# A change to a kernel

A Trainium2 kernel in raw Bass. Each change is traced through the code before it is run; then its result is given, and at the end why.

## The inputs

From the reference program:

~~~python
D_MODEL = 2048
BATCH = 1
SEQ = 512
DEPTH = 1
MIX_W = D_MODEL
ATT_W = MIX_W // 2
HEAD_DIM = 128
N_ATT_HEADS = ATT_W // HEAD_DIM
CONV_W = MIX_W // 4
CONV_TAPS = 3
POOL_W = MIX_W - ATT_W - CONV_W
POOL_WINDOWS = (2, 4, 8, 16)
POOL_GROUP = POOL_W // len(POOL_WINDOWS)
Q_BLOCK = 128
LN_EPS = 1e-5
DEEPNORM_ALPHA = (2 * DEPTH) ** 0.25
DEEPNORM_BETA = (8 * DEPTH) ** -0.25
IN_WIDTHS = (ATT_W, ATT_W, ATT_W, ATT_W, N_ATT_HEADS,
             CONV_W, CONV_W, CONV_W, CONV_W, POOL_W, POOL_W)
IN_W = sum(IN_WIDTHS)
IN_SPLITS = tuple(sum(IN_WIDTHS[:i + 1]) for i in range(len(IN_WIDTHS) - 1))
CHUNK = 64
D_MIX = D_MODEL
ATTN_WIDTH = D_MIX // 2
SSD_WIDTH = D_MIX - ATTN_WIDTH
ATTN_HEAD_DIM = 128
ATTN_Q_HEADS = ATTN_WIDTH // ATTN_HEAD_DIM
ATTN_KV_HEADS = 2
ROPE_THETA = 500000.0
ROPE_PARTIAL_DIV = 4
IDX_HEADS = 16
IDX_HEAD_DIM = 64
IDX_TOPK_MAX = 256
SSD_HEAD_DIM = 64
SSD_HEADS = SSD_WIDTH // SSD_HEAD_DIM
SSD_GROUPS = 4
SSD_STATE = 128
SSD_CONV = 4
def setup_inputs(seed=0):
    out = dict(first_inputs(seed))
    for name, value in second_inputs(seed + 1).items():
        if name != "x":
            out[name + "_2"] = value
    return out
def setup_inputs(seed=0):
    import zlib
    import numpy as np
    out = dict(_drawn_inputs(seed))
    spreads = {}
    factors = {'pool_scale': 4.027, 'conv_b_2': 8.0, 'd_skip_2': 2.692, 'ln_b_2': 5.569}
    for name, (base, spread) in spreads.items():
        noise = np.random.default_rng([zlib.crc32(name.encode()), seed]).standard_normal(out[name].shape)
        drawn = base * np.exp(spread * noise) if base else spread * noise
        out[name] = __import__('jax').numpy.asarray(drawn.astype(out[name].dtype))
    for name, factor in factors.items():
        out[name] = (out[name] * factor).astype(out[name].dtype)
    return out
~~~

## The kernel

This version passes the check below. Parts that the changes do not touch are left out, as marked.

~~~python
from contextlib import ExitStack, contextmanager
import concourse.bass as bass
from concourse import mybir
import numpy as np
P = 128
S = 512
D = 2048
QB = S // P
KT = D // P
UNIT = 1024
UK = UNIT // P
HEADS = 8
# ... lines 13 to 23 left out
T_CONV = T_HEAD1 + 4 * HEADS
T_POOL = T_CONV + 4 * 4
T_BACK1 = T_POOL + 2 * 4
T_MISC = T_BACK1 + 16
T_SSD = T_MISC + 1
T_IDX = T_SSD + 6 * GROUPS
T_KV = T_IDX + 8
T_HEAD2 = T_KV + 4
T_BACK2 = T_HEAD2 + 2 * HEADS
# ... lines 33 to 45 stand in the diff
    def __init__(self, eng, sem):
        self.eng, self.sem, self.n, self.off = eng, sem, 0, 0
    def __call__(self, ins):
        ins.then_inc(self.sem, 1)
        self.n += 1
        self.eng.wait_ge(self.sem, self.off + self.n)
# ... lines 52 to 62 left out
def tile_at(first, n, i=0, per=0):
    return (first + n) // 2 + i * (per // 2), (first + n) % 2
BACK_ORDER = [list(range(12)) + [15, 14, 13, 12], list(range(8, 16)) + list(range(8))]
def block_kernel(nc, x_t, x_rows, w_fg, stream, params, pool_w, ln1, ln2, rope_idx, rope_qk, out):
    fp32, fp32r = mybir.dt.float32, mybir.dt.float32r
    ACT, ALU, AX = mybir.ActivationFunctionType, mybir.AluOpType, mybir.AxisListType.X
    MULT, ADD, SUB, MIN, MAX = ALU.mult, ALU.add, ALU.subtract, ALU.min, ALU.max
    h_rows = nc.dram_tensor("h_rows", [S, D], fp32, kind="Internal").ap()
    with ExitStack() as ctx:
        def sb(name, shape, dt=fp32):
            return ctx.enter_context(nc.sbuf_tensor(name, shape, dt))
        def sem(name):
            return ctx.enter_context(nc.semaphore(name))
        planes_hi = sb("planes_hi", [P, KT, S], fp32r)
        planes_lo = sb("planes_lo", [P, KT, S], fp32r)
        feats = sb("feats", [P, KT, S])
        raw = sb("raw", [P, 4, UNIT])
        w_hi = sb("w_hi", [P, 4, UNIT], fp32r)
        w_lo = sb("w_lo", [P, 4, UNIT], fp32r)
        kT = sb("kT", [P, 2, S])
        vN = sb("vN", [P, 2, QB, P])
        qT = sb("qT", [P, S])
        vT = sb("vT", [P, S])
# ... lines 86 to 89 left out
        bias = sb("bias", [P, QB, S])
# ... lines 91 to 93 left out
        rope_q = sb("rope_q", [P, 2, S])
# ... lines 95 to 98 left out
        par = sb("par", [P, NPAR])
# ... lines 100 to 105 left out
        chunk_decay = sb("chunk_decay", [P, QB, 16])
# ... lines 107 to 111 left out
        rstd = sb("rstd", [P, QB, 2])
        top8 = sb("top8", [P, QB, 8])
        ea = sb("ea", [SSD_HEADS, 1])
        sqrt_table = sb("sqrt_table", [P, 1])
        causal = rope_q[:, 1, :]
        cum_row = rope_q[0:SSD_HEADS, 0, :]
# ... lines 118 to 123 stand in the diff
        fg_raw = vN[:, 0, 0, :].rearrange("p (k c) -> p k c", k=KT)
# ... lines 125 to 130 stand in the diff
        Z = [[probsT[:, 0, :], probsT[:, 1, :]], [feats[:, 4, :], feats[:, 5, :]]]
        LB = [tmp[:, :], probsT[:, 2, :]]
        EB = [probsT[:, 3, :], qT[:, :]]
        QI = [probs[:, 0, :], probs[:, 1, :], probs[:, 2, :], probs[:, 3, :], probsT[:, 0, :], probsT[:, 1, :],
              feats[:, 0, :], feats[:, 1, :]]
        RELU = [[tmp, qT, vT], [gT, probsT[:, 2, :], probsT[:, 3, :]]]
        banks = [ctx.enter_context(nc.psum_tensor(f"bank{i}", [P, S], fp32)) for i in range(8)]
# ... lines 138 to 143 stand in the diff
        acc_taken = sem("acc_taken")
        x_loaded = [sem(f"x_loaded{c}") for c in range(len(X_CUTS))]
        fg_loaded, fg_zeroed = sem("fg_loaded"), sem("fg_zeroed")
        first_hi, first_ready = sem("first_hi"), sem("first_ready")
        par_loaded, poolw_loaded = sem("par_loaded"), sem("poolw_loaded")
        rope_i_loaded, rope_q_loaded = sem("rope_i_loaded"), sem("rope_q_loaded")
        consts, waits_passed = sem("consts"), sem("waits_passed")
        plane_hi, planes_ready = sem("plane_hi"), sem("planes_ready")
        act_steps, dve_steps, pool_steps = sem("act_steps"), sem("dve_steps"), sem("pool_steps")
        fg_turn = sem("fg_turn")
        cum_ready, cum_turned = sem("cum_ready"), sem("cum_turned")
        cum_row_ready, cum_spread = sem("cum_row_ready"), sem("cum_spread")
        scores_done, logits_ready = sem("scores_done"), sem("logits_ready")
        probs_ready, probs_scaled = sem("probs_ready"), sem("probs_scaled")
        probs_turned, probsT_ready, pv_done = sem("probs_turned"), sem("probsT_ready"), sem("pv_done")
        gate_exp, feat_done = sem("gate_exp"), sem("feat_done")
        v_turned, v_ready = sem("v_turned"), sem("v_ready")
        pool_in, pool_done = sem("pool_in"), sem("pool_done")
        resid_loaded = [sem("resid_loaded0"), sem("resid_loaded1")]
        ln_loaded, rows_taken = sem("ln_loaded"), sem("rows_taken")
        var_ready, root_ready, rstd_ready = sem("var_ready"), sem("root_ready"), sem("rstd_ready")
# ... lines 165 to 170 stand in the diff
        relu_done = sem("relu_done")
        keys_found, keys_taken = sem("keys_found"), sem("keys_taken")
        k_roped, q_roped = sem("k_roped"), sem("q_roped")
        conv_done, silu_exp, silu_done = sem("conv_done"), sem("silu_exp"), sem("silu_done")
        ssd_mm, ssd_vec, ssd_exp = sem("ssd_mm"), sem("ssd_vec"), sem("ssd_exp")
# ... lines 176 to 178 left out
        def _(sp):
# ... lines 180 to 182 left out
            def load_x(c):
                k0, k1 = X_CUTS[c]
                sp.dma_start(feats[:, k0:k1, :], x_t[:, k0:k1, :]).then_inc(x_loaded[c], 16)
            sp.dma_start(fg_raw, w_fg).then_inc(fg_loaded, 16)
# ... lines 187 to 195 left out
            sp.wait_ge(first_ready, 2)
            load(1, 2)
            sp.wait_ge(first_ready, 3)
            load(1, 3)
            with sp.Fori(2, ROUNDS) as m:
# ... lines 201 to 207 stand in the diff
            def select(ap, op, fill, base, pattern, mult):
                step(nc.gpsimd.affine_select(out=ap, in_=ap, compare_op=op, fill=fill, base=base,
                                             pattern=pattern, channel_multiplier=mult))
            nc.gpsimd.memset(w_hi[:, 0:2, :].bitcast(fp32), 0.0).then_inc(fg_zeroed, 1)
# ... lines 212 to 221 left out
            def low_part(m, s):
                pool.wait_ge(hi_ready, 4 * m + s - 3)
                nc.gpsimd.tensor_sub(w_lo[:, s, :], raw[:, s, :], w_hi[:, s, :].bitcast(fp32)).then_inc(lo_ready, 1)
            def low_parts(start, end):
# ... lines 226 to 247 stand in the diff
                return nc.tensor.matmul(o, a, b, start=start, stop=stop)
            def turn(o, a):
                k = a.shape[0]
                return nc.tensor.transpose(o, a, ident[0:k, 0:k])
            def project_first():
                pe.wait_ge(first_ready, 2)
                for e in range(KT):
# ... lines 255 to 257 left out
                    pe.wait_ge(planes_ready, e + 1)
                    hi, lo = w_hi[:, 2 + u, P * k:P * k + P], w_lo[:, 2 + u, P * k:P * k + P]
                    mm(M[:, :], fg_w[:, e, :], planes_hi[:, e, :], e == 0, False)
                    fg_last = mm(M[:, :], fg_w[:, e, :], planes_lo[:, e, :], False, e == KT - 1)
                    if k == UK - 1:
                        fg_last.then_inc(unit_used, 1)
                    mm(ACC[1][:, :], hi, planes_hi[:, e, :], e == 0, False)
                    mm(ACC[1][:, :], hi, planes_lo[:, e, :], False, False)
                    last = mm(ACC[1][:, :], lo, planes_hi[:, e, :], False, e == KT - 1)
                last.then_inc(unit_used, 2)
            def project(tile, acc_before, planes_cut=None, between=None):
                m, p = tile
                if acc_before is not None:
                    pe.wait_ge(acc_taken, acc_before)
                for u in range(2):
                    s = 2 * p + u
                    pe.wait_ge(lo_ready, 4 * m + s - 3)
                    for k in range(UK):
                        e = u * UK + k
                        if planes_cut is not None:
                            pe.wait_ge(planes_ready, planes_cut(e))
                        hi, lo = w_hi[:, s, P * k:P * k + P], w_lo[:, s, P * k:P * k + P]
                        mm(ACC[p][:, :], hi, planes_hi[:, e, :], e == 0, False)
                        mm(ACC[p][:, :], hi, planes_lo[:, e, :], False, False)
                        last = mm(ACC[p][:, :], lo, planes_hi[:, e, :], False, e == KT - 1)
# ... lines 283 to 288 stand in the diff
                    mm(B[i][:, 0:n], qT[:, P * i:n], kT[:, g, 0:n]).then_inc(scores_done, 1)
            def head_turn(a):
                for i in range(QB):
                    pe.wait_ge(probs_scaled, 4 * a + i + 1)
                    for j in range(i + 1):
                        last = turn(B[j][:, P * i:P * i + P], probs[:, i, P * j:P * j + P])
                last.then_inc(probs_turned, 1)
            def head_pv(a, g, dst=O):
                pe.wait_ge(probsT_ready, a + 1)
                for j in range(QB):
                    last = mm(dst[:, P * j:S], vN[:, g, j, :], probsT[:, j, P * j:S], j == 0, j == QB - 1)
                last.then_inc(pv_done, 1)
            def turn_v(dst, src):
                for j in range(QB):
                    last = turn(dst[:, P * j:P * j + P], src[:, P * j:P * j + P])
                last.then_inc(v_turned, 1)
            def turn_and_spread(h):
                pe.wait_ge(acc_taken, T_HEAD1 + 4 * h + 3)
# ... lines 307 to 310 left out
                mm(O[:, :], ones[0:HEADS, :], cum_row[0:HEADS, :]).then_inc(cum_spread, 1)
            def attn_start1(a):
                pe.wait_ge(acc_taken, T_HEAD1 + 4 * a + 2)
# ... lines 314 to 349 left out
            def pool_window(g):
                pe.wait_ge(pool_in, 4 - g)
                mm(O[:, :], poolw[:, g, :], tmp[:, :]).then_inc(pool_done, 1)
# ... lines 353 to 363 left out
            def project_back(blk, first, after_unit, after_row_block):
                for db in range(4):
                    if db >= 2:
                        pe.wait_ge(rows_taken, 16 * blk + 4 * (db - 1))
                    for q in range(4 if db < 3 else 2):
                        m, p = tile_at(first, 4 * db + q)
                        for u in range(2):
                            s = 2 * p + u
                            pe.wait_ge(lo_ready, 4 * m + s - 3)
                            for k in range(2):
                                n = 4 * q + 2 * u + k
                                if db == 0:
                                    pe.wait_ge(planes_ready, (16 if blk == 0 else 48) + n + 1)
                                for r in range(QB):
                                    last = back_products(blk, db, n, s, k, r)
                            last.then_inc(unit_used, 1)
                            if db == 0 and 2 * q + u in after_unit:
                                after_unit[2 * q + u]()
                for r in range(QB):
                    for v in range(4):
                        m, p = tile_at(first, 14 + v // 2)
                        s = 2 * p + v % 2
                        if r == 0:
                            pe.wait_ge(lo_ready, 4 * m + s - 3)
                        for k in range(2):
                            last = back_products(blk, 3, 8 + 2 * v + k, s, k, r)
                        if r == QB - 1:
                            last.then_inc(unit_used, 1)
                        elif v == 3:
                            last.then_inc(rows_summed, 1)
# ... lines 394 to 416 stand in the diff
                for k, src in enumerate(srcs):
                    for i in range(QB):
# ... lines 419 to 424 stand in the diff
                pe.wait_ge(idx_roped, t + 1)
                for i in range(1, QB):
# ... lines 427 to 429 left out
                    for half in range(2):
# ... lines 431 to 433 left out
                        mm(SCORES[half][i - 1][:, 0:n], QI[t][lanes, P * i:n], k_idx[lanes, 0:n]).then_inc(idx_scored, 1)
            def ssd_tile(n):
                project(tile_at(T_SSD, n), T_SSD + n - SK - 1)
            def ssd_turn(g):
                xbc = XBC[g % 2]
                pe.wait_ge(silu_done, 6 * g + 4)
                for c in range(QB):
                    chunk = slice(P * c, P * c + P)
                    last = mm(B[0][:, chunk], xbc[:, 0, chunk], xbc[:, 1, chunk])
                last.then_inc(ssd_mm, 1)
                for src, dst in ((0, B[3]), (2, O), (3, M)):
# ... lines 445 to 449 left out
                    last.then_inc(ssd_mm, 1)
            def ssd_states(g):
                pe.wait_ge(ssd_vec, VEC_STEPS * g + 3)
                for c in range(QB - 1):
                    dst = (B[3] if c < 2 else O)[:, 256 * (c % 2):256 * (c % 2) + 256]
                    last = mm(dst, vT[:, P * c:P * c + P], states[:, c, :])
                last.then_inc(ssd_mm, 1)
            def ssd_spread(g, r):
                pe.wait_ge(ssd_vec, VEC_STEPS * g + (4, 6, 10, 13)[r])
                mm([M, O][r % 2][:, :], ones[0:SSD_HEADS, :], gT[0:SSD_HEADS, :]).then_inc(ssd_mm, 1)
            def ssd_head(g, r):
# ... lines 461 to 463 left out
                for c in range(QB):
                    chunk = slice(P * c, P * c + P)
                    last = mm(dst[lanes, chunk], xdt[:, c, 64 * r:64 * r + 64], L[:, chunk], True, c == 0)
                    if c:
                        last = mm(dst[lanes, chunk], states[:, c, 64 * r:64 * r + 64], E[:, chunk], False, True)
                last.then_inc(ssd_mm, 1)
            def ssd_squares(g):
                pe.wait_ge(ssd_vec, VEC_STEPS * g + 17)
                mm(M[:, :], ones[:, :], LB[0], True, False)
# ... lines 473 to 479 stand in the diff
                    ssd_turn(g)
                ssd_tile(6 * it + 1)
                if g < 0:
                    prepare()
                else:
# ... lines 485 to 491 stand in the diff
                    ssd_head(g, 0)
                    ssd_spread(g, 2)
                ssd_tile(6 * it + 4)
# ... lines 495 to 511 left out
            pe.wait_ge(acc_taken, T_KV + 4 - SK)
# ... lines 513 to 534 left out
        def _(act):
            step = Steps(act, act_steps)
            def signal(ins, s, value):
                ins.then_inc(s, 1)
                act.wait_ge(s, value)
# ... lines 540 to 546 left out
            def turn_round(tile, end=False):
                m, p = tile
                if not end:
                    for u in range(2):
                        round_unit(m + 1, 2 * p + u)
# ... lines 552 to 557 left out
            def head_exps(a):
                for i in range(QB):
                    n = P * (i + 1)
                    act.wait_ge(logits_ready, 4 * a + i + 1)
                    signal(nc.scalar.activation(probs[:, i, 0:n], probs[:, i, 0:n], ACT.Exp, bias=nmax[:, i:i + 1],
                                                scale=-1.0, accum_out=rowsum[:, i:i + 1]),
                           probs_ready, 4 * a + i + 1)
# ... lines 565 to 623 left out
            for n in range(4):
                for k, dst in enumerate((gT[:, :], padded[:, 16:16 + S])):
                    t = tile_at(T_POOL, 2 * n + k)
                    if 2 * n + k < 7:
                        turn_round(t)
                    if k == 0:
                        act.wait_ge(feat_done, HEADS + 4 + n)
# ... lines 631 to 637 stand in the diff
                    if n == KT - 1:
                        turn_round(tile_at(first, 0))
                        turn_round(tile_at(first, 1))
                        act.wait_ge(feat_done, 16 * (blk + 1))
                    cut_hi(BACK_ORDER[blk][n], 16 + 32 * blk + n + 1)
                    if n in after_cut:
                        after_cut[n]()
                def load_resid(db):
                    act.dma_start(resid[db % 2][:, :, :],
# ... lines 647 to 657 stand in the diff
                        load_resid(db + 1)
                    for q in ((2, 3), range(4), range(4), (0, 1))[db]:
                        t = tile_at(first, 4 * db + q)
                        turn_round(t, end=t[0] + 1 >= ROUNDS)
                step(nc.scalar.activation(sqrt_table[:, :], ones[:, 0:1], ACT.Sqrt))
                def root(r):
# ... lines 664 to 703 stand in the diff
            turn_round(tile_at(T_MISC, 0))
            take(tile_at(T_MISC, 0), gT[:, :], T_MISC - SK + 1)
            R = [probs[0:SSD_HEADS, k, :] for k in range(4)]
# ... lines 707 to 713 left out
            def ssd_tile(it, k):
                n = 6 * it + k
                t = tile_at(T_SSD, n)
                turn_round(t)
                if k == 0 and it >= 2:
                    ssd_root(it - 2)
                if it == GROUPS:
                    if k == 0:
                        act.wait_ge(feat_done, 16 + 2 * (it - 1))
                    take(t, QI[k], T_SSD - SK + n + 1)
                    return
                if k < 4:
                    if 4 * it + k:
                        act.wait_ge(conv_done, 4 * it + k)
                    take(t, padded[:, 16:16 + S], T_SSD - SK + n + 1)
                    act.wait_ge(conv_done, 4 * it + k + 1)
                    src = XBC[it % 2][:, k, :]
                else:
                    if it >= 2:
# ... lines 733 to 739 stand in the diff
                signal(nc.scalar.activation(gate[:, :], src, ACT.Exp, scale=-1.0), silu_exp, n + 1)
            def ssd_exps(g, r):
# ... lines 742 to 750 left out
            def relu_scores(t):
                for i in range(1, QB):
                    for half in range(2):
# ... lines 754 to 758 left out
                        signal(nc.scalar.activation(RELU[half][i - 1][:, 0:w], SCORES[half][i - 1][:, 0:w], ACT.Relu),
                               relu_done, n)
            for it in range(GROUPS + 1):
# ... lines 762 to 768 stand in the diff
            t = tile_at(T_IDX, 6)
            turn_round(t)
# ... lines 771 to 794 left out
            with step.loop(1, HEADS, 0) as h:
# ... lines 796 to 799 left out
                take(t, tmp[:, :], T_HEAD2 - SK + 2 * h + 1)
                t = tile_at(T_HEAD2, 1, h, 2)
                turn_round(t)
# ... lines 803 to 809 stand in the diff
            step = Steps(dve, dve_steps)
            def signal(ins, s, value):
                ins.then_inc(s, 1)
                dve.wait_ge(s, value)
# ... lines 814 to 817 left out
            def col(name, i=0):
                return par[:, at(PC[name] + i)]
# ... lines 820 to 822 left out
            def cut_lo(k, value):
                dve.wait_ge(plane_hi, value)
# ... lines 825 to 932 left out
            for n, g in enumerate((3, 2, 1, 0)):
# ... lines 934 to 937 left out
                dve.wait_ge(acc_taken, T_POOL + 2 * n + 2)
# ... lines 939 to 945 left out
                step(V.tensor_mul(tmp[:, 0:w - 1], src[:, 16:16 + w - 1], par[:, PC["inv_count"]:PC["inv_count"] + w - 1]))
# ... lines 947 to 953 left out
            def back_and_norm(blk, first):
                def take_rows(db, r):
                    signal(stt(feats[:, 4 * r + db, :], resid[db % 2][:, r, :], ALPHA, BACK_SETS[blk][db % 2][r][:, :],
                               MULT, ADD), rows_taken, 16 * blk + 4 * db + r + 1)
                    step(V.bn_stats(stats[:, r, db, :], feats[:, 4 * r + db, :]))
                def scales(r):
                    n = 4 * blk + r + 1
                    dve.wait_ge(root_ready, n)
                    step(V.reciprocal(rstd[:, r, 0:1], rstd[:, r, 0:1]))
                    signal(V.tensor_scalar(rstd[:, r, 1:2], mv[:, r, 0:1], rstd[:, r, 0:1], -1.0, MULT, MULT),
# ... lines 964 to 1004 stand in the diff
                waited()
                step(V.stream_shuffle(scratch[0:lanes, :], src[0:lanes, :], mask))
                step(V.tensor_mul(scratch[0:lanes, :], scratch[0:lanes, :], table[0:lanes, 1, :]))
                step(V.tensor_mul(dst[0:lanes, :], src[0:lanes, :], table[0:lanes, 0, :]))
                ins = V.tensor_add(dst[0:lanes, :], dst[0:lanes, :], scratch[0:lanes, :])
# ... lines 1010 to 1015 left out
            R = [probs[0:SSD_HEADS, k, :] for k in range(4)]
            dve.wait_ge(acc_taken, T_MISC - SK + 1)
            step(V.tensor_copy(R[0], gT[64:80, :]))
            step(V.tensor_scalar(R[0], R[0], par[0:SSD_HEADS, PC["dt_bias"]:PC["dt_bias"] + 1], None, ADD))
# ... lines 1020 to 1030 left out
            for c in range(QB):
                chunk, end = slice(P * c, P * c + P), P * c + P - 1
                ins = V.tensor_scalar(R[1][:, chunk], cumT[:, chunk], -1.0, cumT[:, end:end + 1], MULT, ADD)
# ... lines 1034 to 1040 left out
            for k, dst in enumerate((cumN, dtN, wN, ecumN, widxN)):
                ins = V.tensor_copy(dst[:, :, :], M[:, 64 * k:64 * k + 64].rearrange("p (c h) -> p c h", c=QB))
                if k < 4:
# ... lines 1044 to 1051 stand in the diff
                if it == GROUPS:
                    rope(QI[k], QI[k], P, rope_i, swap8, idx_roped, k + 1, padded[:, 16:16 + S])
                    return
                if k < 4:
# ... lines 1056 to 1058 left out
                    for c in (2, 1, 0):
                        ins = stt(dst, padded[:, 13 + c:13 + c + S], col("conv_w2", 4 * ch + c), dst, MULT, ADD)
# ... lines 1061 to 1095 left out
            def operands(g, r, value):
                dve.wait_ge(ssd_exp, EXP_STEPS * g + 2 * r + 2)
                L, E = LB[r % 2], EB[r % 2]
# ... lines 1099 to 1112 left out
            def ssd_gated(g):
                dve.wait_ge(ssd_mm, MM_STEPS * g + 13)
                for t in range(2):
# ... lines 1116 to 1118 left out
                    ins = V.tensor_mul(sq, z, z)
# ... lines 1120 to 1128 left out
            for it in range(GROUPS + 1):
# ... lines 1130 to 1134 left out
                if it >= 2:
                    ssd_normed(it - 2)
                if it >= 1:
# ... lines 1138 to 1144 stand in the diff
                    dve.wait_ge(ssd_mm, MM_STEPS * g + 6)
                    pick_row(g, 1, 6)
                    segments(g, 0, 7)
# ... lines 1148 to 1153 left out
                if it == 1:
                    dve.wait_ge(rope_i_loaded, 16)
# ... lines 1156 to 1161 stand in the diff
                    segments(g, 2, 12)
                    operands(g, 1, 13)
                silu_tile(6 * it + 3)
# ... lines 1165 to 1173 left out
            def sum_scores(t):
                for i in range(1, QB):
                    for half in range(2):
# ... lines 1177 to 1180 left out
                        if t == 0 and half == 0:
                            ins = V.tensor_scalar(bias[:, i, 0:w], relu, wi, None, MULT)
                        else:
                            ins = stt(bias[:, i, 0:w], relu, wi, bias[:, i, 0:w], MULT, ADD)
                        signal(ins, idx_summed, n)
            def rope_q_idx(t):
                dve.wait_ge(acc_taken, T_IDX - SK + t + 1)
# ... lines 1188 to 1241 left out
    half = rot // 2
# ... lines 1243 to 1261 left out
def kernel(**inputs):
# ... lines 1263 to 1288 left out
    par = np.zeros((P, NPAR), np.float32)
    def put(name, x):
        par[:x.shape[0], PC[name]:PC[name] + x.shape[1]] = x
    put("b_f", a["b_f"][0][:, None])
    put("conv_w", a["conv_w"][0].reshape(3, 4, P).transpose(2, 1, 0).reshape(P, 12))
    put("pool_scale", a["pool_scale"][0].reshape(4, P).T)
    put("conv_w2", np.stack([a["conv_w_2"][0][:, c:c + P] for c in xbc_tiles]).transpose(2, 0, 1).reshape(P, 64))
    put("conv_b2", np.stack([a["conv_b_2"][0][c:c + P] for c in xbc_tiles]).T)
    put("dt_bias", a["dt_bias_2"][0][:, None])
# ... lines 1298 to 1303 stand in the diff
        "x_t": np.ascontiguousarray(x.T.reshape(KT, P, S).transpose(1, 0, 2)),
        "x_rows": x,
        "w_fg": np.ascontiguousarray(w1[:, 4096:4104].reshape(KT, P, 8).transpose(1, 0, 2)),
# ... lines 1307 to 1321 left out
~~~

## The check

Each version is built for the chip and then run in the instruction-level simulator with its race detector on. The run must end, and the outputs must be finite and agree with the reference within bounds. A version can fail by a data race, a semaphore race, a deadlock, NaN or inf, wrong values, a read of memory that it has not written, or a refusal by the build. The simulator fills memory that was never written with NaN and refuses most reads of bytes that still belong to an earlier tile.

## Change 1, to the kernel above

~~~diff
--- before.py
+++ after.py
@@ -33,13 +33,14 @@
 T_END = T_BACK2 + 16
 ROUNDS = T_END // 2
 NORM_CUTS = [(0, 1024, 1536, D)] * (QB - 1) + [(0, 640, 1344, D)]
-STORES = 16 * 3
+HALF = D // 2
+STORED = [16 * QB, 16 * QB + 16 * 3 * QB]
 BACK_TILES = 16
 X_CUTS = [(0, 2), (2, 4), (4, 8), (8, 12), (12, KT)]
 PC = {}
 NPAR = 0
 for _name, _n in (("b_f", 1), ("conv_w", 12), ("pool_scale", 4), ("conv_w2", 64), ("conv_b2", 16),
-                  ("dt_bias", 1), ("a_log", 1), ("d_skip", 8), ("norm_w", 8), ("inv_count", 16)):
+                  ("dt_bias", 1), ("a_log", 1), ("d_skip", 8), ("norm_w", 8), ("inv_count", 16), ("ln1_g", KT), ("ln1_b", KT)):
     PC[_name] = NPAR
     NPAR += _n
 class Steps:
@@ -118,6 +119,8 @@
         poolw = probsT[:, 0, :].rearrange("p (g d) -> p g d", g=4)
         gamma = probsT[:, :, :].rearrange("p a b -> p (a b)")
         beta = wide[:, :]
+        gamma1 = [kT[:, 0, :], kT[:, 1, :], rope_q[:, 0, :], rope_q[:, 1, :]]
+        beta1 = [vN[:, 0, :, :].rearrange("p j n -> p (j n)"), vN[:, 1, :, :].rearrange("p j n -> p (j n)"), qT, vT]
         xdt = wide[:, 0:1024].rearrange("p (c f) -> p c f", c=QB)
         states = wide[:, 1024:2048].rearrange("p (c f) -> p c f", c=QB)
         resid = [bias, probs]
@@ -125,6 +128,10 @@
         fg_w = w_hi[:, 0:2, :].rearrange("p s (k c) -> p (s k) c", c=P)
         def norm_part(r, i):
             return feats[:, 4 * r:4 * r + 4, :].rearrange("p a b -> p (a b)")[:, NORM_CUTS[r][i]:NORM_CUTS[r][i + 1]]
+        def row(r):
+            return feats[:, 4 * r:4 * r + 4, :].rearrange("p a b -> p (a b)")
+        def half_row(r, i):
+            return row(r)[:, HALF * i:HALF * i + HALF]
         rope_i = feats[:, 6:8, :]
         k_idx = vN[:, 1, :, :].rearrange("p j n -> p (j n)")
         XBC = [probs, feats]
@@ -138,6 +145,7 @@
         ACC, B, O, M = banks[0:2], banks[2:6], banks[6], banks[7]
         SETS = [B, [ACC[1], ACC[0], O, M]]
         BACK_SETS = [SETS, SETS[::-1]]
+        TURNED = [B, B, [O, M, B[0], B[1]], [B[2], B[3], O, M]]
         SCORES = [[B[1], B[2], B[3]], [B[0], O, M]]
         raw_loaded = [sem(f"raw_loaded{s}") for s in range(4)]
         hi_ready, lo_ready, unit_used = sem("hi_ready"), sem("lo_ready"), sem("unit_used")
@@ -165,6 +173,8 @@
         rows_scaled, rows_normed = sem("rows_scaled"), sem("rows_normed")
         rest_normed, rows_summed = sem("rest_normed"), sem("rows_summed")
         rows_turned, rows_stored = sem("rows_turned"), sem("rows_stored")
+        rest_scaled, act_scaled, bank_scaled = sem("rest_scaled"), sem("act_scaled"), sem("bank_scaled")
+        ln1_loaded = [sem(f"ln1_loaded{db}") for db in range(4)]
         prep_turn, prep_turned = sem("prep_turn"), sem("prep_turned")
         prep_ready, decay_spread = sem("prep_ready"), sem("decay_spread")
         idx_roped, idx_scored, idx_summed = sem("idx_roped"), sem("idx_scored"), sem("idx_summed")
@@ -201,7 +211,7 @@
                 for s in range(4):
                     sp.wait_ge(lo_ready, 4 * m + s - 7)
                     load(m, s)
-            sp.wait_ge(rows_stored, 2 * STORES * QB)
+            sp.wait_ge(rows_stored, STORED[1])
         @block.gpsimd
         def _(pool):
             step = Steps(pool, pool_steps)
@@ -226,22 +236,15 @@
                 with pool.Fori(start, end) as m:
                     for s in range(4):
                         low_part(m, s)
-            def norm_rows(blk):
-                pool.wait_ge(ln_loaded, 32 * (blk + 1))
+            def norm_rows2():
+                pool.wait_ge(ln_loaded, 32)
                 for r in range(QB):
-                    n, part = 4 * blk + r + 1, norm_part(r, 0)
-                    pool.wait_ge(rows_scaled, n)
+                    part = norm_part(r, 0)
+                    pool.wait_ge(rows_scaled, QB + r + 1)
                     step(nc.gpsimd.tensor_mul(part, part, gamma[:, 0:NORM_CUTS[r][1]]))
                     nc.gpsimd.tensor_add(part, part, beta[:, 0:NORM_CUTS[r][1]]).then_inc(rows_normed, 1)
-            m = T_MISC // 2
-            low_parts(1, m)
-            low_part(m, 0)
-            low_part(m, 1)
-            norm_rows(0)
-            low_part(m, 2)
-            low_part(m, 3)
-            low_parts(m + 1, ROUNDS)
-            norm_rows(1)
+            low_parts(1, ROUNDS)
+            norm_rows2()
         @block.tensor
         def _(pe):
             def mm(o, a, b, start=True, stop=True):
@@ -283,6 +286,25 @@
                     last.then_inc(unit_used, 1)
                     if u == 0 and between is not None:
                         between()
+            def project_half(tile, half, acc_before=None):
+                m, p = tile
+                if acc_before is not None:
+                    pe.wait_ge(acc_taken, acc_before)
+                tokens = slice(256 * half, 256 * half + 256)
+                for u in range(2):
+                    s = 2 * p + u
+                    if half == 0:
+                        pe.wait_ge(lo_ready, 4 * m + s + 1)
+                    for k in range(UK):
+                        e = u * UK + k
+                        if e % 4 == 0:
+                            pe.wait_ge(planes_ready, 32 + 4 * (2 * half + 1) + e // 4 + 1)
+                        hi, lo = w_hi[:, s, P * k:P * k + P], w_lo[:, s, P * k:P * k + P]
+                        mm(ACC[p][:, tokens], hi, planes_hi[:, e, tokens], e == 0, False)
+                        mm(ACC[p][:, tokens], hi, planes_lo[:, e, tokens], False, False)
+                        last = mm(ACC[p][:, tokens], lo, planes_hi[:, e, tokens], False, e == KT - 1)
+                    if half == 1:
+                        last.then_inc(unit_used, 1)
             def head_scores(g):
                 for i in range(QB):
                     n = P * (i + 1)
@@ -394,23 +416,32 @@
                         if (r, v) in after_row_block:
                             after_row_block[r, v]()
             def turn_rows(r):
-                pe.wait_ge(rows_normed, r + 1)
-                pe.wait_ge(rest_normed, 2 * r + 2)
+                pe.wait_ge(rows_scaled, r + 1)
+                pe.wait_ge(rest_scaled, r + 1)
                 if r == 0:
                     pe.wait_ge(rows_taken, 12)
-                if r == 1:
+                if r == 2:
                     pe.wait_ge(rows_taken, 16)
-                if r >= 2:
-                    pe.wait_ge(planes_ready, 32 + 4 * (r - 1))
                 for b in range(4):
+                    if r == 1:
+                        pe.wait_ge(planes_ready, 32 + b + 1)
+                    if r == 2 and b >= 2:
+                        pe.wait_ge(planes_ready, 32 + 4 + b - 1)
+                    if r == 3:
+                        pe.wait_ge(planes_ready, 32 + 4 + b + 3)
                     for k in range(4):
-                        last = turn(SETS[r % 2][b][:, P * k:P * k + P], feats[:, 4 * r + b, P * k:P * k + P])
+                        last = turn(TURNED[r][b][:, P * k:P * k + P], feats[:, 4 * r + b, P * k:P * k + P])
                     last.then_inc(rows_turned, 1)
-            project_back(0, T_BACK1, {0: lambda: pool_window(0)}, {(3, 0): lambda: turn_rows(0)})
-            for r in range(1, QB):
-                turn_rows(r)
+            project_back(0, T_BACK1, {0: lambda: pool_window(0)},
+                         {(2, 0): lambda: turn_rows(0), (3, 2): lambda: turn_rows(1)})
             SK = BACK_TILES
-            project(tile_at(T_MISC, 0), T_MISC - SK - 1, lambda e: 32 + 4 * (QB - 1) + e // 4 + 1)
+            pe.wait_ge(rows_taken, 14)
+            project_half(tile_at(T_MISC, 0), 0, T_MISC - SK - 1)
+            turn_rows(2)
+            project_half(tile_at(T_SSD, 0), 0)
+            turn_rows(3)
+            project_half(tile_at(T_MISC, 0), 1)
+            project_half(tile_at(T_SSD, 0), 1)
             def prepare():
                 pe.wait_ge(prep_turn, 5)
                 srcs = [cumT[:, :]] + [probs[0:SSD_HEADS, k, :] for k in range(4)]
@@ -419,6 +450,7 @@
                         c = 64 * k + 16 * i
                         last = turn(M[:, c:c + 16], src[:, P * i:P * i + P])
                 last.then_inc(prep_turned, 1)
+            def spread_decay():
                 pe.wait_ge(prep_ready, 1)
                 mm(O[:, 0:64], last_row[:, :], ecumN[:, :, :].rearrange("p c h -> p (c h)")).then_inc(decay_spread, 1)
             def idx_scores(t):
@@ -473,7 +505,8 @@
                 mm(M[:, :], ones[:, :], LB[1], False, True).then_inc(ssd_mm, 1)
             for it in range(GROUPS + 1):
                 g = it - 1
-                ssd_tile(6 * it)
+                if it:
+                    ssd_tile(6 * it)
                 if g >= 1:
                     ssd_squares(g - 1)
                 if g >= 0:
@@ -485,7 +518,9 @@
                     ssd_states(g)
                     ssd_spread(g, 0)
                 ssd_tile(6 * it + 2)
-                if g >= 0:
+                if g < 0:
+                    spread_decay()
+                else:
                     ssd_spread(g, 1)
                 ssd_tile(6 * it + 3)
                 if g >= 0:
@@ -631,7 +666,7 @@
                     take(t, dst, T_POOL + 2 * n + k + 1)
                     if k == 0:
                         exp_gate(HEADS + 4 + n + 1)
-            def back_and_norm(blk, first, rows_in, ln, dst, after_cut):
+            def back_and_norm(blk, first, rows_in, after_cut):
                 act.wait_ge(unit_used, 2 * first)
                 act.wait_ge(feat_done, 16 * blk + 15)
                 for n in range(KT):
@@ -647,11 +682,16 @@
                                   rows_in[:, S * db:S * db + S].rearrange("(m p) d -> p m d", p=P))\
                         .then_inc(resid_loaded[db % 2], 16)
                 if blk:
-                    act.wait_ge(rows_stored, STORES * QB)
+                    act.wait_ge(rows_stored, STORED[0])
                 load_resid(0)
                 load_resid(1)
-                act.dma_start(gamma, ln[0:1, :].to_broadcast([P, D])).then_inc(ln_loaded, 16)
-                act.dma_start(beta, ln[1:2, :].to_broadcast([P, D])).then_inc(ln_loaded, 16)
+                if blk:
+                    for db in range(4):
+                        cols = slice(S * db, S * db + S)
+                        act.dma_start(gamma1[db][:, :], ln1[0:1, cols].to_broadcast([P, S])).then_inc(ln1_loaded[db], 16)
+                        act.dma_start(beta1[db][:, :], ln1[1:2, cols].to_broadcast([P, S])).then_inc(ln1_loaded[db], 16)
+                    act.dma_start(gamma, ln2[0:1, :].to_broadcast([P, D])).then_inc(ln_loaded, 16)
+                    act.dma_start(beta, ln2[1:2, :].to_broadcast([P, D])).then_inc(ln_loaded, 16)
                 for db in range(4):
                     if db in (1, 2):
                         act.wait_ge(rows_taken, 16 * blk + 4 * db)
@@ -664,40 +704,61 @@
                     n = 4 * blk + r + 1
                     act.wait_ge(var_ready, n)
                     signal(nc.scalar.activation(rstd[:, r, 0:1], mv[:, r, 1:2], ACT.Sqrt, bias=EPS), root_ready, n)
-                def scale_rows(r):
-                    n, part = 4 * blk + r + 1, norm_part(r, 0)
+                def scale_rows(r, part):
+                    n = 4 * blk + r + 1
                     act.wait_ge(rstd_ready, n)
                     signal(nc.scalar.activation(part, part, ACT.Identity, bias=rstd[:, r, 1:2], scale=rstd[:, r, 0:1]),
                            rows_scaled, n)
                 def store_rows(r):
-                    n = 4 * blk + r + 1
-                    for i, ready, value in ((1, rest_normed, 2 * n - 1), (0, rows_normed, n), (2, rest_normed, 2 * n)):
+                    for i, ready, value in ((1, rest_normed, 2 * r + 1), (0, rows_normed, r + 1),
+                                            (2, rest_normed, 2 * r + 2)):
                         act.wait_ge(ready, value)
-                        act.dma_start(dst[P * r:P * r + P, NORM_CUTS[r][i]:NORM_CUTS[r][i + 1]], norm_part(r, i))\
+                        act.dma_start(out[P * r:P * r + P, NORM_CUTS[r][i]:NORM_CUTS[r][i + 1]], norm_part(r, i))\
                             .then_inc(rows_stored, 16)
                 def cut_turned(r):
                     for b in range(4):
-                        act.wait_ge(rows_turned, 4 * r + b + 1)
+                        n, bank = 4 * r + b + 1, TURNED[r][b]
+                        if b < 2:
+                            act.wait_ge(rows_turned, n)
+                            for k in range(4):
+                                cols, e = bank[:, P * k:P * k + P], 4 * b + k
+                                ins = nc.scalar.activation(cols, cols, ACT.Identity,
+                                                           bias=par[:, PC["ln1_b"] + e:PC["ln1_b"] + e + 1],
+                                                           scale=par[:, PC["ln1_g"] + e:PC["ln1_g"] + e + 1])
+                            signal(ins, act_scaled, 2 * r + b + 1)
+                        else:
+                            act.wait_ge(bank_scaled, 2 * r + b - 1)
                         signal(nc.scalar.activation(
                             planes_hi[:, 4 * b:4 * b + 4, P * r:P * r + P],
-                            SETS[r % 2][b][:, :].rearrange("p (k n) -> p k n", k=4), ACT.Copy),
-                            plane_hi, 32 + 4 * r + b + 1)
-                for r in range(QB):
-                    root(r)
-                    scale_rows(r)
-                    if blk == 0 and r == 2:
-                        cut_turned(0)
-                    if blk and r:
-                        store_rows(r - 1)
+                            bank[:, :].rearrange("p (k n) -> p k n", k=4), ACT.Copy), plane_hi, 32 + n)
+                def store_z(r):
+                    act.wait_ge(rest_scaled, r + 1)
+                    act.dma_start(h_rows[P * r:P * r + P, :], row(r)).then_inc(rows_stored, 16)
                 if blk == 0:
+                    root(0)
+                    scale_rows(0, half_row(0, 0))
+                    root(1)
+                    scale_rows(1, half_row(1, 0))
+                    cut_turned(0)
+                    root(2)
+                    scale_rows(2, half_row(2, 0))
                     turn_round(tile_at(first, 14))
-                    for r in range(1, QB):
-                        cut_turned(r)
+                    cut_turned(1)
                     turn_round(tile_at(first, 15))
-                    for r in range(QB - 1):
-                        store_rows(r)
-                store_rows(QB - 1)
-            back_and_norm(0, T_BACK1, x_rows, ln1, h_rows, {1: lambda: turn_round(tile_at(T_POOL, 7))})
+                    root(3)
+                    scale_rows(3, half_row(3, 0))
+                    cut_turned(2)
+                    cut_turned(3)
+                    for r in range(QB):
+                        store_z(r)
+                else:
+                    for r in range(QB):
+                        root(r)
+                        scale_rows(r, norm_part(r, 0))
+                        if r:
+                            store_rows(r - 1)
+                    store_rows(QB - 1)
+            back_and_norm(0, T_BACK1, x_rows, {1: lambda: turn_round(tile_at(T_POOL, 7))})
             SK = BACK_TILES
             act.wait_ge(planes_ready, 48)
             act.dma_start(rope_q[:, :, :], rope_qk).then_inc(rope_q_loaded, 16)
@@ -733,7 +794,7 @@
                         act.wait_ge(feat_done, 16 + 2 * (it - 1))
                     src = Z[it % 2][k - 4]
                     if it == 1:
-                        act.wait_ge(rows_stored, STORES * QB)
+                        act.wait_ge(rows_stored, STORED[0])
                     take(t, src, T_SSD - SK + n + 1)
                 if n:
                     act.wait_ge(silu_done, n)
@@ -762,7 +823,7 @@
                 for k in range(6):
                     ssd_tile(it, k)
                     if it == 1 and k == 0:
-                        act.wait_ge(rows_stored, STORES * QB)
+                        act.wait_ge(rows_stored, STORED[0])
                         act.dma_start(rope_i, rope_idx).then_inc(rope_i_loaded, 16)
                     if it and 1 <= k <= 4:
                         ssd_exps(it - 1, k - 1)
@@ -803,7 +864,7 @@
                 act.wait_ge(feat_done, 16 + 2 * GROUPS + h)
                 take(t, gT[:, :], T_HEAD2 - SK + 2 * h + 2)
                 exp_gate(17 + h)
-            back_and_norm(1, T_BACK2, h_rows, ln2, out, {3: lambda: head_exps(2 * HEADS - 1)})
+            back_and_norm(1, T_BACK2, h_rows, {3: lambda: head_exps(2 * HEADS - 1)})
         @block.vector
         def _(dve):
             V = nc.vector
@@ -964,41 +1025,77 @@
                            rstd_ready, n)
                 def norm_rows(r):
                     c = NORM_CUTS[r][1]
-                    rest = feats[:, 4 * r:4 * r + 4, :].rearrange("p a b -> p (a b)")[:, c:D]
+                    rest = row(r)[:, c:D]
                     step(stt(rest, rest, mv[:, r, 0:1], gamma[:, c:D], SUB, MULT))
                     for i in (1, 2):
                         part = norm_part(r, i)
                         signal(stt(part, part, rstd[:, r, 0:1], beta[:, NORM_CUTS[r][i]:NORM_CUTS[r][i + 1]], MULT, ADD),
-                               rest_normed, 2 * (4 * blk + r) + i)
-                def cut_turned(r):
-                    for b in range(4):
-                        n = 32 + 4 * r + b + 1
-                        dve.wait_ge(plane_hi, n)
-                        signal(V.tensor_sub(planes_lo[:, 4 * b:4 * b + 4, P * r:P * r + P],
-                                            SETS[r % 2][b][:, :].rearrange("p (k n) -> p k n", k=4),
-                                            planes_hi[:, 4 * b:4 * b + 4, P * r:P * r + P].bitcast(fp32)),
-                               planes_ready, n)
-                for db in range(3):
-                    dve.wait_ge(resid_loaded[db % 2], 16 * (2 * blk + db // 2 + 1))
-                    dve.wait_ge(unit_used, 2 * (first + 4 * db + 4))
-                    for r in range(QB):
-                        take_rows(db, r)
-                dve.wait_ge(resid_loaded[1], 16 * (2 * blk + 2))
-                dve.wait_ge(ln_loaded, 32 * (blk + 1))
-                for r in range(QB):
+                               rest_normed, 2 * r + i)
+                def row_done(r):
                     if r < QB - 1:
                         dve.wait_ge(rows_summed, (QB - 1) * blk + r + 1)
                     else:
                         dve.wait_ge(unit_used, 2 * (first + 16))
                     take_rows(3, r)
                     signal(V.bn_aggr(mv[:, r, :], stats[:, r, :, :]), var_ready, 4 * blk + r + 1)
-                    scales(r)
-                    if blk == 0 and r == QB - 1:
-                        cut_turned(0)
-                    norm_rows(r)
+                def scale_rest(r):
+                    part = half_row(r, 1)
+                    signal(V.tensor_scalar(part, part, rstd[:, r, 0:1], rstd[:, r, 1:2], MULT, ADD), rest_scaled, r + 1)
+                def scale_turned(r):
+                    for b in (2, 3):
+                        dve.wait_ge(rows_turned, 4 * r + b + 1)
+                        for k in range(4):
+                            cols, e = TURNED[r][b][:, P * k:P * k + P], 4 * b + k
+                            ins = V.tensor_scalar(cols, cols, col("ln1_g", e), col("ln1_b", e), MULT, ADD)
+                        signal(ins, bank_scaled, 2 * r + b - 1)
+                def cut_turned(r):
+                    for b in range(4):
+                        n = 32 + 4 * r + b + 1
+                        dve.wait_ge(plane_hi, n)
+                        signal(V.tensor_sub(planes_lo[:, 4 * b:4 * b + 4, P * r:P * r + P],
+                                            TURNED[r][b][:, :].rearrange("p (k n) -> p k n", k=4),
+                                            planes_hi[:, 4 * b:4 * b + 4, P * r:P * r + P].bitcast(fp32)),
+                               planes_ready, n)
+                def finish_resid(db):
+                    dve.wait_ge(resid_loaded[db % 2], 16 * (2 * blk + db // 2 + 1))
+                    if blk:
+                        x = resid[db % 2][:, :, :]
+                        dve.wait_ge(ln1_loaded[db], 32)
+                        step(V.tensor_mul(x, x, gamma1[db][:, :].unsqueeze(1).to_broadcast([P, QB, S])))
+                        step(V.tensor_add(x, x, beta1[db][:, :].unsqueeze(1).to_broadcast([P, QB, S])))
+                for db in range(3):
+                    finish_resid(db)
+                    dve.wait_ge(unit_used, 2 * (first + 4 * db + 4))
+                    for r in range(QB):
+                        take_rows(db, r)
+                finish_resid(3)
                 if blk == 0:
-                    for r in range(1, QB):
-                        cut_turned(r)
+                    row_done(0)
+                    scales(0)
+                    scale_rest(0)
+                    row_done(1)
+                    scales(1)
+                    scale_rest(1)
+                    scale_turned(0)
+                    row_done(2)
+                    cut_turned(0)
+                    scales(2)
+                    scale_rest(2)
+                    scale_turned(1)
+                    row_done(3)
+                    cut_turned(1)
+                    scales(3)
+                    scale_rest(3)
+                    scale_turned(2)
+                    cut_turned(2)
+                    scale_turned(3)
+                    cut_turned(3)
+                else:
+                    dve.wait_ge(ln_loaded, 32)
+                    for r in range(QB):
+                        row_done(r)
+                        scales(r)
+                        norm_rows(r)
             back_and_norm(0, T_BACK1)
             SK = BACK_TILES
             def rope(dst, src, lanes, table, mask, ins_signal, value, scratch):
@@ -1044,8 +1141,9 @@
                     step(ins)
                 else:
                     signal(ins, prep_ready, 1)
-            dve.wait_ge(decay_spread, 1)
-            step(V.tensor_copy(chunk_decay[:, :, :], O[:, 0:64].rearrange("p (c h) -> p c h", c=QB)))
+            def take_decay():
+                dve.wait_ge(decay_spread, 1)
+                step(V.tensor_copy(chunk_decay[:, :, :], O[:, 0:64].rearrange("p (c h) -> p c h", c=QB)))
             def silu_tile(n):
                 it, k = divmod(n, 6)
                 dve.wait_ge(acc_taken, T_SSD - SK + n + 1)
@@ -1138,7 +1236,7 @@
                     ssd_rows(g)
                     pick_row(g, 0, 4)
                 if it == 1:
-                    dve.wait_ge(rows_stored, STORES * QB)
+                    dve.wait_ge(rows_stored, STORED[0])
                 silu_tile(6 * it)
                 if it >= 1:
                     ssd_carry(g)
@@ -1156,6 +1254,8 @@
                     rope(k_idx, k_idx, 64, rope_i, swap8, None, 0, bias[:, 0, :])
                     step(V.tensor_copy(k_idx[64:128, :], k_idx[0:64, :]))
                 silu_tile(6 * it + 2)
+                if it == 0:
+                    take_decay()
                 if it >= 1:
                     dve.wait_ge(ssd_mm, MM_STEPS * g + 9)
                     pick_row(g, 3, 11)
@@ -1298,6 +1398,8 @@
     put("a_log", a["a_log_2"][0][:, None])
     put("d_skip", np.repeat(a["d_skip_2"][0], 64).reshape(8, P).T)
     put("norm_w", a["ssd_norm_w_2"][0].reshape(8, P).T)
+    put("ln1_g", a["ln_g"][0].reshape(KT, P).T)
+    put("ln1_b", a["ln_b"][0].reshape(KT, P).T)
     put("inv_count", np.broadcast_to(np.float32(1) / np.arange(1, 17, dtype=np.float32), (P, 16)))
     x = a["x"][0]
     arrays = {
~~~

### Trace

1. The diff in order.
   - Constants: `STORES` becomes `HALF` and `STORED = [64, 256]`; `par` gains 32 columns.
   - Views: `gamma1` and `beta1` over kT, rope_q, vN, qT, vT; `row` and `half_row`; `TURNED` banks for the four row blocks.
   - Semaphores: `rest_scaled`, `act_scaled`, `bank_scaled`, `ln1_loaded[4]`.
   - SP: its last wait uses `STORED[1]`.
   - Pool: `norm_rows(0)` goes, and `low_parts(1, ROUNDS)` runs unbroken before `norm_rows2()`.
   - PE: `project_half` is new; `turn_rows` has new waits and banks; turns 0 and 1 move into `project_back`; turns 2 and 3 interleave with half projections of tiles T_MISC and T_SSD; `spread_decay` is split off; the SSD loop skips tile 0.
   - ACT: layer-1 gamma and beta load in phase 2; `scale_rows`, `cut_turned` and `store_z` are changed or new; the row order is rewritten.
   - DVE: `scale_rest`, `scale_turned`, `finish_resid` and `take_decay` are new; the order is rewritten.
   - Host: ln1_g and ln1_b go into par.

2. Constants. `store_z` runs four times at 16 each, giving 64 = 16 * QB. Phase 2 stores 3 * 4 * 16 = 192 more, giving 256. Both values of `STORED` agree. `par` grows by 128 bytes per partition, which is small. For par, `x.T` of `reshape(KT, P)` gives [P, 16]: column e holds feature 128e + p. The turned block for b, k has features 512b + 128k + p, so e = 4b + k agrees.

3. Does `turn_rows(0)` at (2, 0) overwrite a bank still in use? For blk 0, db = 2 uses SETS[0] = B and db = 3 uses [ACC[1], ACC[0], O, M]. `TURNED[0]` is B, and PE waits `rows_taken` 12, which is all rows of db = 2. It also waits rows_scaled 1 (ACT, first half) and rest_scaled 1 (DVE, second half). DVE reaches these after rows_summed 1, issued at r = 0, v = 3, before the turn. No cycle arises.

4. `turn_rows(1)` at (3, 2) uses B again, so each bank b must have been cut. PE waits planes_ready 32 + b + 1, that is 33 to 36, from DVE `cut_turned(0)`. DVE gets there after `row_done(2)`, which needs rows_summed 3. PE signals that at r = 2, v = 3, before (3, 2). ACT's `cut_turned(0)` waits rows_turned 1 and 2 and bank_scaled 1 and 2. PE's `turn_rows(0)` gives the first two and DVE's `scale_turned(0)`, before `row_done(2)`, the last two, so the chain closes.

5. In-place scaling in PSUM: ACT scales b = 0, 1 and DVE scales b = 2, 3, with fp32 operands that both engines may read and write. For b = 2, ACT waits bank_scaled 2r + 1; DVE signals 2r + b - 1 = 2r + 1. For b = 3 both are 2r + 2. DVE's cut of each bank follows plane_hi, so the two engines take turns per bank.
   ACT's four scaling instructions write cols 0 to 511 and the increment is on the last one. The Trainium skill on PSUM calls the ScalarE queue strict FIFO, and `signal` waits before the copy reads them.

6. Now PE after `project_back`: `pe.wait_ge(rows_taken, 14)`, then `project_half(tile_at(T_MISC, 0), 0, T_MISC - SK - 1)`. At 14, rows 0 and 1 of db = 3 are out of ACC[1] and ACC[0], which covers both accumulators. `row_done(3)`, the 16th take, needs unit_used 2 * (first + 16), already issued by PE. The accumulators are therefore free.

7. What does `project_half` wait on? It has `pe.wait_ge(lo_ready, 4 * m + s + 1)`. Pool's `low_part(m, s)` increments lo_ready by one, with m from 1 and s from 0 to 3. For m = 1, s = 0 the count becomes 1; in general it is 4m + s - 3 once (m, s) is done. `project` and `project_back` wait exactly `4 * m + s - 3`. SP reloads with `wait_ge(lo_ready, 4 * m + s - 7)`, the count of (m - 1, s), which confirms the numbering. So `4 * m + s + 1` = 4(m + 1) + s - 3 is the count for slot s of the next round.

8. Can that next-round count arrive early? Let M0 = T_MISC // 2. The old Pool code did `low_part(m, 0)` and `low_part(m, 1)` for T_MISC before its norm, which fits T_MISC even, so p = 0. With s = 0 PE waits lo_ready 4*M0 + 1. The increment is by `low_part(M0 + 1, 0)`, which first does `pool.wait_ge(hi_ready, 4 * m + s - 3)` = 4*M0 + 1.
   That hi increment comes from ACT's `round_unit(m + 1, 2 * p + u)` inside `turn_round`. The body of `round_unit` is left out, but its callers are printed. Tile T_BACK1 + 15 = T_MISC - 1 has m = M0 - 1, p = 1; its `turn_round` rounds (M0, 2) and (M0, 3), whose last number is 4*M0. The next one, (M0 + 1, 0), comes only with `turn_round(tile_at(T_MISC, 0))`.

9. Where does ACT issue that? After `back_and_norm(0, ...)` and `act.wait_ge(planes_ready, 48)`. Within `back_and_norm(0)`, ACT must also pass `cut_turned(2)`, waiting rows_turned 9 and 10. PE raises these in `turn_rows(2)`, which is issued after the first `project_half`. So PE waits lo_ready 4*M0 + 1, Pool waits hi_ready 4*M0 + 1, and ACT waits rows_turned 9 from PE. DVE waits rows_turned 11 in `scale_turned(2)`. SP cannot help. This is a closed cycle.
   The question is whether lo_ready could run four higher by an unseen increment. Then every `4 * m + s - 3` wait of the passing code would be met a round early, and w_lo would be read before being written. The printed protocol excludes that.
   Were T_MISC odd, s = 2 would need 4*M0 + 3, again next-round data whose rounding is behind the same ACT wait.
   The slot itself adds a second obstacle: (M0 + 1, 0) overwrites w_hi[:, 0], which PE has yet to read, and unit_used for it comes only with half 1.

10. Remaining places, briefly. planes_ready in `project_half`: half 0, e // 4 = 3 waits 32 + 4 + 4 = 40, row blocks 0 and 1, matching tokens 0 to 255; half 1 waits up to 48. The second half's start flag clears bits of the bank, but half 0 is finished and the Trainium skill on PSUM says data stays. For phase 2, DVE rebuilds h from stored z as z * gamma1 + beta1 after ln1_loaded 32, two DMAs of 16 each. `prepare` and `take_decay` move consistently in PE and DVE order. None of this is reached past the stall.

11. Forecast. Nothing found precedes the first `project_half`, and the waits in steps 3 to 5 close. The wait `4 * m + s + 1` can never be met on any schedule, because its producer needs ACT past rows that PE turns later. The run should stop with PE, Pool, ACT and DVE all waiting.

Verdict before the run: it deadlocks (chance of passing: 3 in 100).

### Result

The version deadlocked.

~~~text
DeadlockException: Deadlock detected!
simulate(): machine quiescent with 16 timeline(s) still parked — deadlock:
  core 0 I-10211: parked on SemWait { wait: SyncWait { sync_type: semaphore, id: 157, ant_name: Some("rows_turned"), wait_mode: sem_ge_imm, wait_value: Some(11), wait_reg: None }, receive_overhead_ns: 7 }
  core 0 I-11978: parked on SemWait { wait: SyncWait { sync_type: semaphore, id: 105, ant_name: Some("lo_ready"), wait_mode: sem_ge_reg, wait_value: None, wait_reg: Some("SP_tmp_93") }, receive_overhead_ns: 0 }
  core 0 I-162: parked on SemWait { wait: SyncWait { sync_type: semaphore, id: 104, ant_name: Some("hi_ready"), wait_mode: sem_ge_reg, wait_value: None, wait_reg: Some("Pool_tmp_159") }, receive_overhead_ns: 35 }
  core 0 I-3863: parked on SemWait { wait: SyncWait { sync_type: semaphore, id: 105, ant_name: Some("lo_ready"), wait_mode: sem_ge_imm, wait_value: Some(147), wait_reg: None }, receive_overhead_ns: 12 }
  core 0 I-8301: parked on SemWait { wait: SyncWait { sync_type: semaphore, id: 157, ant_name: Some("rows_turned"), wait_mode: sem_ge_imm, wait_value: Some(9), wait_reg: None }, receive_overhead_ns: 8 }
[cut]
~~~

## Trying a fix

Steps 7 and 9 found it. The parked PE wait for `lo_ready` 147 is `4 * m + s + 1` with m = 36, s = 2: step 9's odd case, not step 8's even one. The repair must supply slot (36, 2)'s own count, 143, in `project_half`.

~~~diff
--- before.py
+++ after.py
@@ -295,5 +295,5 @@
                     s = 2 * p + u
                     if half == 0:
-                        pe.wait_ge(lo_ready, 4 * m + s + 1)
+                        pe.wait_ge(lo_ready, 4 * m + s - 3)
                     for k in range(UK):
                         e = u * UK + k
~~~

T_MISC now waits for 143 and 144, and tile T_SSD for 145 and 146. ACT rounds both pairs with `turn_round` of back tiles 14 and 15, ahead of `cut_turned(2)`, so the cycle opens. `planes_ready` then serves each half at 40 and 48. The risk is a fault hidden behind the stall: the new bank order, the split `spread_decay`, or the phase 2 views holding gamma and beta. The printed waits around these close, so a pass is likely. Chance of passing: 84 in 100.

The patched version passed the check.

The run confirms that the stall is gone and that no second fault lay behind it for this check; the patched version was not run on a chip. The patch cures the fault. It gives up no part of the change and no overlap, and no other printed `lo_ready` wait on PE has the slip. The forecast's count of what ACT has rounded leans on the left-out body of `round_unit`, though its callers are printed.

## Why change 1 failed

The rule is the code's own semaphore arithmetic: one increment per slot from m = 1 makes `4 * m + s - 3` the count that certifies (m, s). A consumer that waits for a later slot is safe only if that slot's producer needs nothing queued behind the wait. Before the change, `project` served T_MISC with the right threshold, after all the row turns. A chip would hang as well, because the increment lies behind PE's own later instructions (not run).

The trace in hindsight. Steps 7 and 9 decided it, with step 9's odd branch, 4*M0 + 3, as the actual case. The cause is right, but the tile's parity is wrong. Step 8, "fits T_MISC even, so p = 0": false, m = 36 and p = 1 give T_MISC = 73. Step 8, "has m = M0 - 1, p = 1": tile 72 has m = 36, p = 0. Step 8, "The next one, (M0 + 1, 0), comes only with" the `turn_round` of T_MISC: false, tile 72's `turn_round` rounds (37, 0) and (37, 1), up to count 146, and T_MISC's rounds (37, 2) and (37, 3). Steps 8 and 9 give 4*M0 + 1, or 145, for PE's `lo_ready` wait and Pool's `hi_ready` wait: both are 147. Step 1, "turns 0 and 1 move into `project_back`": turn 0 was already there, at (3, 0), and moves to (2, 0). Step 9, "(M0 + 1, 0) overwrites w_hi[:, 0]": the slot is 2. Step 10, "`prepare` and `take_decay` move": `prepare` keeps its place after `ssd_tile(6 * it + 1)`, and only its closing product moves, as `spread_decay`. The pass of the patched version supports, in the simulator, the waits closed in steps 3 to 6 and 10.

To carry over. When a projection routine is rewritten with its own semaphore wait, turn the threshold back into a round and slot and compare it with the producer's count. If it names a later slot, follow that producer to see whether it needs instructions queued behind the wait.
